# Transformer block with attention, spatial gating and top-4 expert routing

A Trainium2 kernel in raw Bass, and a series of changes to it. Each change is traced through the code, then its result is given.

The kernel runs the dense part of a transformer block first (projections, attention, spatial gating, output projection, second norm, router) and then the experts, one item at a time, followed by overflow items. The sync engine streams weights into the 12 slots of `ring`; each fill raises `arrived[j]`, and from the second expert on a slot is refilled after `chunk_used`, `gu_ready` or `yd_ready` reports that the tensor engine has read it. For each item GPSIMD gathers token rows into `xg`, the tensor engine transposes and multiplies them, the vector and scalar engines form the gated activation and the weighted result in `yrow`, and GPSIMD adds `yrow` into `out_rows`. Explicit semaphores with thresholds computed from the item number order this per-item work.

## The inputs

The reference program's inputs, by name, type and shape:

~~~text
x: float32 [1, 512, 1024]
norm1_g: float32 [1, 1024]
w_in: float32 [1, 1024, 4608]
q_norm_g: float32 [1, 64]
k_norm_g: float32 [1, 64]
rel_bias: float32 [1, 8, 513]
sg_ln_g: float32 [1, 512]
sg_ln_b: float32 [1, 512]
sg_w: float32 [1, 4, 128, 128]
sg_b: float32 [1, 4, 128]
w_branch_a: float32 [1, 512, 1024]
w_branch_b: float32 [1, 512, 1024]
w_out: float32 [1, 1024, 1024]
norm2_g: float32 [1, 1024]
router_w: float32 [1, 1024, 32]
router_b: float32 [1, 32]
w_gate_up: float32 [1, 32, 1024, 2048]
b_gate_up: float32 [1, 32, 2048]
w_down: float32 [1, 32, 1024, 1024]
b_down: float32 [1, 32, 1024]
~~~

## The kernel

This version passes the check below. Parts that the changes do not touch are left out, as marked.

~~~python
from contextlib import ExitStack
import concourse.bass as bass
from concourse import mybir
ALU = mybir.AluOpType
ACT = mybir.ActivationFunctionType
AX_X = mybir.AxisListType.X
F32 = mybir.dt.float32
I32 = mybir.dt.int32
U32 = mybir.dt.uint32
P = 128
SLOTS = 12
CHUNK = 2048
REG = 2048
NEG = -1e30
def block_kernel(nc, x, norm1_g, w_in, q_norm_g, k_norm_g, rel_bias, sg_ln_g, sg_ln_b, sg_w, sg_b,
                 w_branch_a, w_branch_b, w_out, norm2_g, router_w, router_b,
                 w_gate_up, b_gate_up, w_down, b_down, out):
    _, S, D = x.shape
    H, REL = rel_bias.shape[1:]
    DH = q_norm_g.shape[1]
    G = sg_w.shape[1]
    SGW = sg_ln_g.shape[1]
    AW = H * DH
    E = router_w.shape[2]
    FF = w_down.shape[2]
    TOPK = 4
    CLIP = (REL - 1) // 2
    LIMIT, ALPHA, EPS = 7.0, 1.702, 1e-6
    T = S // P
    KD = D // P
    FT = FF // P
    HP = H // 2
    SIZES = (64, 96, 128)
    EXTRA = S * TOPK // P - 1
    PAIRC = 256
    assert T == 4 and KD == 8 and FT == 8 and AW == 512 and SGW == 512 and DH == 64 and G == 4
    UNITS = 8 + 4 + 8 + 8 + 4
    U_BASE, B_BASE, A_BASE, O_BASE = 8, 12, 20, 28
# ... lines 39 to 55 left out
    DENSE = len(chunks)
    SHIFT = SLOTS - DENSE % SLOTS
    def slot(c):
        return (c + SHIFT) % SLOTS
    def uses(c):
        return sum(slot(b) == slot(c) for b in range(c + 1))
    SLOT_USES = [sum(slot(b) == j for b in range(DENSE)) for j in range(SLOTS)]
    def in_chunk(n):
        return [c for c, (kind, _, _) in enumerate(chunks) if kind == "in"][n]
    UNIT_CHUNK = {}
# ... lines 66 to 71 left out
    BRANCH_CHUNK = {(kind, half): [c for c, (k, _, _) in enumerate(chunks) if k == kind][half]
                    for kind in "ab" for half in range(2)}
    h2_rows = nc.dram_tensor("h2_rows", (S, D), F32, kind="Internal").ap()
    rel_rows = nc.dram_tensor("rel_rows", (H, 5 * P), F32, kind="Internal").ap()
# ... lines 76 to 79 left out
    with ExitStack() as ctx:
        def sb(name, shape, dt=F32):
            return ctx.enter_context(nc.sbuf_tensor(name, shape, dt))
        def sem(name):
            return ctx.enter_context(nc.semaphore(name))
        ring = sb("ring", [P, SLOTS, CHUNK])
        work = sb("work", [P, 13 * REG])
        def region(r, off, n):
            return work[:, r * REG + off:r * REG + off + n]
# ... lines 89 to 118 left out
        TE = T * E
# ... lines 120 to 168 left out
        N_AT, XE_AT, XB_AT, NX_AT = 0, E + 1, E + 1 + EXTRA + 1, E + 1 + 2 * (EXTRA + 1)
        PJ = ctx.enter_context(nc.psum_tensor("PJ", [P, 2, 1024], F32))
        SBK = ctx.enter_context(nc.psum_tensor("SBK", [P, 2, 512], F32))
        TT = ctx.enter_context(nc.psum_tensor("TT", [P, 1024], F32))
        PT, PV = TT[:, 0:512], TT[:, 512:1024]
        YD = SBK[:, :, :].rearrange("p b n -> p (b n)")
# ... lines 175 to 207 left out
        hot_ready, plan_there, plan_ready = sem("hot_ready"), sem("plan_there"), sem("plan_ready")
        gathered, xg_turned, xT_ready = sem("gathered"), sem("xg_turned"), sem("xT_ready")
        gu_ready, chunk_used, g_ready, s_ready, hh_ready = (sem(n) for n in
            ("gu_ready", "chunk_used", "g_ready", "s_ready", "hh_ready"))
        yd_ready, yT_ready, y_turned, y_ready, scattered = (sem(n) for n in
            ("yd_ready", "yT_ready", "y_turned", "y_ready", "scattered"))
        dve_chain, act_chain, pool_chain = sem("dve_chain"), sem("act_chain"), sem("pool_chain")
        def free_before(u):
            return u // 2
        def by_rows(eng, count, body):
            with eng.If(count < SIZES[0] + 1):
                body(SIZES[0])
            with eng.Else():
                with eng.If(count < SIZES[1] + 1):
                    body(SIZES[1])
                with eng.Else():
                    body(SIZES[2])
                eng.nop()
        def settle(eng):
            eng.wait_ge(routed, 1)
        def load(eng, at, most):
            return eng.value_load(table[0:1, bass.ds(at, 1)], min_val=0, max_val=most)
        block = ctx.enter_context(nc.Block())
        @block.sync
        def _(sp):
            for t in range(T):
                sp.dma_start(xin[:, t, :], x_rows[t * P:(t + 1) * P, :]).then_inc(x_in[t], 16)
            for c, (kind, col, _) in enumerate(chunks):
                if c >= SLOTS:
                    sp.wait_ge(unit_ready, chunks[c - SLOTS][2])
                if kind == "in":
                    src, n = w_in[0, :, col:col + PAIRC], PAIRC
                elif kind == "o":
                    src, n = w_out[0, :, col:col + PAIRC], PAIRC
                else:
                    src, n = (w_branch_a if kind == "a" else w_branch_b)[0, :, col:col + 512], 512
                sp.dma_start(ring[:, slot(c), :].rearrange("p (k n) -> p k n", n=n),
                             src.rearrange("(k p) n -> p k n", p=P)).then_inc(arrived[slot(c)], 16)
            def used(i, j):
                if j in (KD - 1, SLOTS - 1):
                    sp.wait_ge(gu_ready if j < KD else yd_ready, i * 2 + 2)
                else:
                    sp.wait_ge(chunk_used, i * (SLOTS - 2) + (j + 1 if j < KD else j))
            def expert_chunk(e, j):
                if j < KD:
                    sp.dma_start(ring[:, j, :], gu_rows[bass.ds(e * D + j * P, P), :]).then_inc(arrived[j], 16)
                else:
                    sp.dma_start(ring[:, j, :].rearrange("p (c n) -> p c n", c=2),
                                 down_rows[bass.ds(e * FF + (j - KD) * 2 * P, 2 * P), :]
                                 .rearrange("(c p) n -> p c n", p=P)).then_inc(arrived[j], 16)
            for j in range(SLOTS):
                sp.wait_ge(unit_ready, chunks[DENSE - SLOTS + j][2])
                expert_chunk(0, j)
            for t in range(T):
                sp.wait_ge(h2_ready, t + 1)
                sp.dma_start(h2_rows[t * P:(t + 1) * P, :], h2[:, t, :]).then_inc(h2_stored, 16)
                sp.dma_start(out_rows[t * P:(t + 1) * P, :], x2[:, t, :]).then_inc(out_stored, 16)
            with sp.Fori(1, E) as i:
                for j in range(SLOTS):
                    used(i - 1, j)
                    expert_chunk(i, j)
            sp.wait_ge(routed, 1)
            n_extra = load(sp, NX_AT, EXTRA)
            with sp.Fori(0, EXTRA) as b:
                with sp.If(b < n_extra):
                    e = load(sp, b + XE_AT, E - 1)
                    for j in range(SLOTS):
                        used(b + (E - 1), j)
                        expert_chunk(e, j)
                with sp.Else():
                    sp.nop()
        @block.gpsimd
        def _(pool):
            made = [0]
            def link(ins):
                made[0] += 1
                ins.then_inc(pool_made, 1)
                pool.wait_ge(pool_made, made[0])
            pool.dma_start(ln_g, sg_ln_g[0:1, :].to_broadcast([P, SGW])).then_inc(ln_in, 16)
            pool.dma_start(ln_b, sg_ln_b[0:1, :].to_broadcast([P, SGW])).then_inc(ln_in, 16)
            pool.dma_start(sgb.rearrange("p g n -> p (g n)"),
                           sg_b.rearrange("l g n -> l (g n)").to_broadcast([P, SGW])).then_inc(ln_in, 16)
            link(nc.gpsimd.memset(ident[:], 0.0))
            link(nc.gpsimd.memset(ones[:], 1.0))
            link(nc.gpsimd.affine_select(out=ident[:], in_=ident[:], compare_op=ALU.not_equal, fill=1.0,
                                         base=0, pattern=[[-1, P]], channel_multiplier=1))
            link(nc.gpsimd.affine_select(out=before_m[:], in_=ones[:], compare_op=ALU.is_gt, fill=0.0,
                                         base=0, pattern=[[1, P]], channel_multiplier=-1))
            link(nc.gpsimd.iota(tokn[:], pattern=[[P, T]], base=0, channel_multiplier=1,
                                allow_small_or_imprecise_dtypes=True))
            pool.wait_ge(sgw_in, 16)
            nc.gpsimd.affine_select(out=sgw_rows, in_=sgw_rows, compare_op=ALU.is_ge, fill=0.0, base=0,
                                    pattern=[[0, G], [-1, P]], channel_multiplier=1).then_inc(sgw_masked, 1)
            pool.wait_ge(rel_stored, 16)
            pool.wait_ge(wT_ready, 1)
            for h in range(H):
                if h >= 2:
                    pool.wait_ge(smax_ready, T * (h - 1))
                src = bass.AP(rel_rows.tensor, h * 5 * P, [[1, P], [1, 4 * P]])
                pool.dma_start(relM[:, h % 2, :], src).then_inc(relM_in, 16)
                pool.wait_ge(relM_in, 16 * (h + 1))
                nc.gpsimd.memset(relM[0:64, h % 2, 0:64], NEG).then_inc(relM_ready, 1)
            pool.wait_ge(unit_ready, A_BASE)
            link(nc.gpsimd.iota(iota_s, pattern=[[1, S]], base=0, channel_multiplier=0,
                                allow_small_or_imprecise_dtypes=True))
            pool.dma_start(g2, norm2_g[0:1, :].to_broadcast([P, D])).then_inc(late_in, 16)
            pool.dma_start(rw, router_w[0].rearrange("(k p) e -> p k e", p=P)).then_inc(late_in, 16)
            pool.wait_ge(unit_ready, O_BASE)
            for t in range(T):
                pool.dma_start(x2[:, t, :], x_rows[t * P:(t + 1) * P, :]).then_inc(x_again, 16)
            link(nc.gpsimd.memset(xg, 0.0))
            pool.wait_ge(unit_ready, UNITS)
            link(nc.gpsimd.iota(iota_e, pattern=[[1, E]], base=0, channel_multiplier=0,
                                allow_small_or_imprecise_dtypes=True))
            pool.dma_start(rb_all, router_b[0:1, :].to_broadcast([P, E])).then_inc(late_in, 16)
            pool.wait_ge(h2_stored, 16 * T)
            pool.wait_ge(out_stored, 16 * T)
            pool.wait_ge(routed, 1)
            def gather(n, item):
                def go(rows_):
                    nc.gpsimd.indirect_dma_start(
                        out=xg[0:rows_, :], out_offset=None, in_=h2_rows[:, :],
                        in_offset=bass.IndirectOffsetOnAxis(ap=plan_i[0:rows_, 0:1], axis=0)).then_inc(gathered, 16)
                pool.wait_ge(plan_ready, item + 1)
                pool.wait_ge(xg_turned, item)
                settle(pool)
                by_rows(pool, n, go)
            def scatter(n, item, first=False):
                def go(rows_):
                    nc.gpsimd.indirect_dma_start(
                        out=out_rows[:, :], out_offset=bass.IndirectOffsetOnAxis(ap=plan_i[0:rows_, 1:2], axis=0),
                        in_=yrow[0:rows_, :], in_offset=None, compute_op=ALU.add).then_inc(scattered, 16)
                pool.wait_ge(y_ready, item + 1)
                if not first:
                    pool.wait_ge(scattered, item * 16)
                settle(pool)
                by_rows(pool, n, go)
            gather(load(pool, N_AT, S), 0)
            gather(load(pool, N_AT + 1, S), 1)
            scatter(load(pool, N_AT, S), 0, first=True)
            with pool.Fori(1, E) as i:
                n, nn = load(pool, i + N_AT, S), load(pool, i + (N_AT + 1), S)
                gather(nn, i + 1)
                scatter(n, i)
            n_extra = load(pool, NX_AT, EXTRA)
            with pool.Fori(0, EXTRA) as b:
                with pool.If(b < n_extra):
                    pool.wait_ge(plan_ready, b + (E + 2))
                    pool.wait_ge(xg_turned, b + (E + 1))
                    settle(pool)
                    nc.gpsimd.indirect_dma_start(
                        out=xg, out_offset=None, in_=h2_rows[:, :],
                        in_offset=bass.IndirectOffsetOnAxis(ap=plan_i[:, 0:1], axis=0)).then_inc(gathered, 16)
                    pool.wait_ge(y_ready, b + (E + 1))
                    pool.wait_ge(scattered, b * 16 + E * 16)
                    settle(pool)
                    nc.gpsimd.indirect_dma_start(
                        out=out_rows[:, :], out_offset=bass.IndirectOffsetOnAxis(ap=plan_i[:, 1:2], axis=0),
                        in_=yrow, in_offset=None, compute_op=ALU.add).then_inc(scattered, 16)
                with pool.Else():
                    pool.nop()
            pool.wait_ge(gathered, n_extra * 16 + (E + 1) * 16)
            pool.wait_ge(scattered, n_extra * 16 + E * 16)
        @block.scalar
        def _(act):
            made = [0]
            def link(ins):
                made[0] += 1
                ins.then_inc(act_chain, 1)
                act.wait_ge(act_chain, made[0])
            act.dma_start(rows[0:KD, :], norm1_g.rearrange("l (k p) -> (l k) p", p=P)).then_inc(rows_in, 16)
            for r, g in ((KD, q_norm_g), (KD + 1, k_norm_g)):
                for half in range(2):
                    act.dma_start(rows[r:r + 1, half * DH:(half + 1) * DH], g[0:1, :]).then_inc(rows_in, 16)
            act.dma_start(sgw_rows, sg_w[0].rearrange("g t s -> t g s")).then_inc(sgw_in, 16)
            act.dma_start(rel_in[0:H, :], rel_bias[0]).then_inc(rel_in_s, 16)
            act.dma_start(bias_rows[:, 0:4, :], b_gate_up.rearrange("l e (m p) -> (l e m) p", p=P)
                          .rearrange("(c r) p -> r c p", r=P)).then_inc(bias_in, 16)
            act.dma_start(bias_rows[:, 4:6, :], b_down.rearrange("l e (m p) -> (l e m) p", p=P)
                          .rearrange("(c r) p -> r c p", r=P)).then_inc(bias_in, 16)
            act.wait_ge(cols_ready, 1)
            for t in range(T):
                act.wait_ge(x_in[t], 16)
                if t:
                    act.wait_ge(x_sq, t)
                nc.scalar.activation(scratch, xin[:, t, :], ACT.Square,
                                     accum_out=stat[:, t:t + 1]).then_inc(x_sq, 1)
            act.wait_ge(x_sq, T)
            link(nc.scalar.activation(rstd[:, 0:T], stat[:, 0:T], ACT.Sqrt, bias=eps[:, 0:1], scale=1.0 / D))
            act.wait_ge(rel_ready, 1)
            act.dma_start(rel_rows[:, :], rel_out[0:H, :]).then_inc(rel_stored, 16)
            act.wait_ge(bias_turned, 1)
            nc.scalar.activation(biasT[:], TT[:, 0:768], ACT.Copy).then_inc(bias_ready, 1)
            act.wait_ge(sgw_turned, 1)
            act.wait_ge(ln_in, 48)
            nc.scalar.activation(wT, SBK[:, 1, :].rearrange("p (g n) -> p g n", g=G), ACT.Copy).then_inc(wT_ready, 1)
            for u in range(4):
                act.wait_ge(unit_ready, u + 1)
                if u:
                    act.wait_ge(qk_var, u)
                else:
                    act.wait_ge(xs_ready, T)
                nc.scalar.activation(scratch, PJ[:, u % 2, :], ACT.Square).then_inc(qk_sq, 1)
                act.wait_ge(qk_var, u + 1)
                if u:
                    act.wait_ge(unit_free[(u - 1) % 2], (u - 1) // 2 + 1)
                nc.scalar.activation(rstd[:, 0:16], stat[:, 0:16], ACT.Sqrt, bias=eps[:, 0:1],
                                     scale=1.0 / DH).then_inc(qk_std, 1)
            for u in (4, 5):
                act.wait_ge(unit_ready, u + 1)
                nc.scalar.activation(vv[:, :, (u - 4) * PAIRC:(u - 3) * PAIRC],
                                     PJ[:, u % 2, :].rearrange("p (t n) -> p t n", t=T),
                                     ACT.Copy).then_inc(unit_free[u % 2], 1)
            for u in (6, 7):
                act.wait_ge(unit_ready, u + 1)
                nc.scalar.activation(vn[:, :, (u - 6) * PAIRC:(u - 5) * PAIRC],
                                     PJ[:, u % 2, :].rearrange("p (t n) -> p t n", t=T),
                                     ACT.Gelu_apprx_tanh).then_inc(unit_free[u % 2], 1)
            for u in range(U_BASE, B_BASE):
                act.wait_ge(unit_ready, u + 1)
                nc.scalar.activation(uT[:, u - U_BASE, :], PJ[:, u % 2, 0:512],
                                     ACT.Gelu_apprx_tanh).then_inc(unit_free[u % 2], 1)
            for c in range(2):
                act.wait_ge(vc_ready, c + 1)
                if c:
                    act.wait_ge(v_var, c)
                nc.scalar.activation(scratch, vn[:, :, c * PAIRC:(c + 1) * PAIRC], ACT.Square).then_inc(vc_sq, 1)
                act.wait_ge(v_var, c + 1)
                nc.scalar.activation(rstd[:, 8 * c:8 * c + 8], stat[:, 8 * c:8 * c + 8], ACT.Sqrt, bias=eps[:, 0:1],
                                     scale=1.0 / P).then_inc(v_std, 1)
            def attend(s):
                if s < T * H:
                    a, n = s, (s % T + 1) * P
                    act.wait_ge(smax_ready, a + 1)
                    if a >= 2:
                        act.wait_ge(probs_turned, a - 1)
                    nc.scalar.activation(prow[:, a % 2, 0:n], srow[:, a % 2, 0:n], ACT.Exp,
                                         bias=nmax[:, a % 2:a % 2 + 1],
                                         accum_out=ssum[:, a % 2:a % 2 + 1]).then_inc(exp_ready, 1)
                if 2 <= s < T * H + 2:
                    a, n = s - 2, ((s - 2) % T + 1) * P
                    act.wait_ge(probs_turned, a + 1)
                    if a >= 2:
# ... lines 451 to 456 left out
            def open_gate(u):
                n = u - B_BASE
                act.wait_ge(unit_ready, u + 1)
                if n >= 2:
                    act.wait_ge(merged_ready, n - 1)
                nc.scalar.activation(gate[:, n % 2, :], PJ[:, u % 2, 0:512], ACT.Sigmoid).then_inc(gate_ready, 1)
# ... lines 463 to 487 left out
            def turned_in(item):
                act.wait_ge(xg_turned, item + 1)
                nc.scalar.activation(xT, TT[:, :].rearrange("p (k n) -> p k n", k=KD), ACT.Copy).then_inc(xT_ready, 1)
            def sigmoids(item):
                def go(n):
                    for half in range(2):
                        ms = slice(4 * half, 4 * half + 4)
                        act.wait_ge(g_ready, item * 2 + (half + 1))
                        nc.scalar.activation(es[:, ms, 0:n], eg[:, ms, 0:n], ACT.Sigmoid,
                                             scale=ALPHA).then_inc(s_ready, 1)
                return go
            def results(item, first=False):
                def go(n):
                    act.wait_ge(y_turned, item + 1)
                    if not first:
                        act.wait_ge(scattered, item * 16)
                    nc.scalar.activation(yrow[0:n, :], TT[0:n, :], ACT.Copy,
                                         scale=plan_w[0:n, 1:2]).then_inc(y_ready, 1)
                return go
            turned_in(0)
            n0 = load(act, N_AT, S)
            by_rows(act, n0, sigmoids(0))
            turned_in(1)
            by_rows(act, n0, results(0, first=True))
            with act.Fori(1, E) as i:
                n = load(act, i + N_AT, S)
                by_rows(act, n, sigmoids(i))
                turned_in(i + 1)
                by_rows(act, n, results(i))
            n_extra = load(act, NX_AT, EXTRA)
            with act.Fori(0, EXTRA) as b:
                with act.If(b < n_extra):
# ... lines 520 to 522 left out
                with act.Else():
                    act.nop()
        @block.vector
        def _(dve):
            made = [0]
            def link(ins):
                made[0] += 1
                ins.then_inc(dve_chain, 1)
                dve.wait_ge(dve_chain, made[0])
            def t_major(ap):
                return ap.rearrange("p (t n) -> p t n", t=T)
# ... lines 534 to 552 left out
            def turned_qk(n):
                dve.wait_ge(qk_turned, n + 1)
                is_k, hp = divmod(n, HP)
                nc.vector.tensor_scalar((kT if is_k else qT)[:, hp, :], SBK[:, n % 2, :],
                                        colT[:, KD + is_k:KD + is_k + 1],
                                        1.0 if is_k else float(DH) ** -0.5, ALU.mult, ALU.mult).then_inc(qk_ready, 1)
# ... lines 559 to 721 left out
            J = EXTRA + 1
# ... lines 723 to 726 left out
            BASE = made[0]
            def plan(e, slots, item, base, at):
                for t in range(T):
                    dve_i = nc.vector.tensor_scalar(onehot[:, t, :], slots, pos[:, t, bass.ds(e, 1)], None, ALU.is_equal)
                    dve_i.then_inc(hot_ready, 1)
                nc.vector.tensor_copy(val_e[:, :, :], vals[:, :, bass.ds(e, 1), :].rearrange("p t o c -> p t (o c)")) \
                    .then_inc(hot_ready, 1)
                dve.wait_ge(plan_there, item + 1)
                nc.vector.tensor_copy(plan_w[:, 0:1], YD[:, 1:2]).then_inc(dve_chain, 1)
                dve.wait_ge(dve_chain, base + at + 1)
                nc.vector.tensor_copy(plan_i[:, 0:1], YD[:, 0:1]).then_inc(plan_ready, 1)
            def take_plan(item, base, at, first=False):
                dve.wait_ge(plan_ready, item + 1)
                if not first:
                    dve.wait_ge(scattered, item * 16)
                nc.vector.tensor_copy(plan_w[:, 1:2], plan_w[:, 0:1]).then_inc(dve_chain, 1)
                nc.vector.tensor_copy(plan_i[:, 1:2], plan_i[:, 0:1]).then_inc(dve_chain, 1)
                dve.wait_ge(dve_chain, base + at + 2)
            def finish(e, item, base, at):
                def go(n):
                    c = at
                    def link_(ins):
                        nonlocal c
                        c += 1
                        ins.then_inc(dve_chain, 1)
                        dve.wait_ge(dve_chain, base + c)
                    for half in range(2):
                        ms = slice(4 * half, 4 * half + 4)
                        g_ps = PJ[:, 0, 512 * half:512 * half + 512].rearrange("p (m n) -> p m n", m=4)[:, :, 0:n]
                        u_ps = PJ[:, 1, 512 * half:512 * half + 512].rearrange("p (m n) -> p m n", m=4)[:, :, 0:n]
                        bg = bguT[:, bass.ds(e * (2 * FT) + 4 * half, 4)].unsqueeze(2).to_broadcast([P, 4, n])
                        bu = bguT[:, bass.ds(e * (2 * FT) + (FT + 4 * half), 4)].unsqueeze(2).to_broadcast([P, 4, n])
                        dve.wait_ge(gu_ready, item * 2 + (half + 1))
                        link_(nc.vector.tensor_tensor(eg[:, ms, 0:n], g_ps, bg, ALU.add))
                        nc.vector.tensor_scalar(eg[:, ms, 0:n], eg[:, ms, 0:n], LIMIT, None, ALU.min).then_inc(g_ready, 1)
                        link_(nc.vector.tensor_tensor(eu[:, ms, 0:n], u_ps, bu, ALU.add))
                        link_(nc.vector.tensor_scalar(eu[:, ms, 0:n], eu[:, ms, 0:n], LIMIT, -LIMIT, ALU.min, ALU.max))
                        dve.wait_ge(g_ready, item * 2 + (half + 1))
                        link_(nc.vector.scalar_tensor_tensor(eu[:, ms, 0:n], eu[:, ms, 0:n], 1.0, eg[:, ms, 0:n],
                                                             ALU.add, ALU.mult))
                        dve.wait_ge(s_ready, item * 2 + (half + 1))
                        nc.vector.tensor_tensor(hh[:, ms, 0:n], eu[:, ms, 0:n], es[:, ms, 0:n], ALU.mult).then_inc(hh_ready, 1)
                    for half in range(2):
                        ms = slice(4 * half, 4 * half + 4)
                        y_ps = YD[:, 512 * half:512 * half + 512].rearrange("p (m n) -> p m n", m=4)[:, :, 0:n]
                        bd = bdT[:, bass.ds(e * KD + 4 * half, 4)].unsqueeze(2).to_broadcast([P, 4, n])
                        dve.wait_ge(yd_ready, item * 2 + (half + 1))
                        nc.vector.tensor_tensor(yT[:, ms, 0:n], y_ps, bd, ALU.add).then_inc(yT_ready, 1)
                    assert c - at == 8
                return go
            first_slots = iota_s[:, 0:P]
            plan(0, first_slots, 0, BASE, 0)
            take_plan(0, BASE, 1, first=True)
            dve.wait_ge(gathered, 16)
            plan(1, first_slots, 1, BASE, 3)
            by_rows(dve, load(dve, N_AT, S), finish(0, 0, BASE, 4))
            B1, STEP = BASE + 12, 11
            with dve.Fori(1, E) as i:
# ... lines 785 to 787 left out
                plan(i + 1, first_slots, i + 1, base, 2)
                by_rows(dve, load(dve, i + N_AT, S), finish(i, i, base, 3))
            B2 = B1 + (E - 1) * STEP
            n_extra = load(dve, NX_AT, EXTRA)
            with dve.Fori(0, EXTRA) as b:
                with dve.If(b < n_extra):
                    e = load(dve, b + XE_AT, E - 1)
                    nb = load(dve, b + XB_AT, 3)
                    base = b * STEP + B2
                    dve.wait_ge(scattered, b * 16 + E * 16)
# ... lines 798 to 804 left out
                with dve.Else():
                    dve.nop()
        @block.tensor
        def _(pe):
            mm = nc.tensor.matmul
            def have(c):
                pe.wait_ge(arrived[slot(c)], 16 * uses(c))
            def wchunk(c, n):
                return ring[:, slot(c), :].rearrange("p (k n) -> p k n", n=n)
# ... lines 814 to 832 left out
            def start_unit(u):
                have(UNIT_CHUNK[u])
                if u >= 2:
                    pe.wait_ge(unit_free[u % 2], free_before(u))
            def by_tokens(u, lhs):
                if u < O_BASE + 2:
                    start_unit(u)
                else:
                    have(UNIT_CHUNK[u])
                    pe.wait_ge(x2_ready, u - O_BASE - 1)
                w = wchunk(UNIT_CHUNK[u], PAIRC)
                for t in range(T):
                    for k in range(KD):
                        last = mm(PJ[:, u % 2, t * PAIRC:(t + 1) * PAIRC], lhs[:, k, t * P:(t + 1) * P], w[:, k, :],
                                  start=(k == 0), stop=(k == KD - 1))
                last.then_inc(unit_ready, 1)
            def turn_qk(n):
                is_k, hp = divmod(n, HP)
                if n >= 2:
                    pe.wait_ge(qk_ready, n - 1)
                for t in range(T):
                    last = nc.tensor.transpose(SBK[:, n % 2, t * P:(t + 1) * P],
                                               qk_rows[is_k][:, t, hp * P:(hp + 1) * P], ident[:])
                last.then_inc(qk_turned, 1)
# ... lines 857 to 865 left out
            def by_features(u, m, ks):
                w = wchunk(UNIT_CHUNK[u], PAIRC)
                for k in ks:
                    last = mm(PJ[:, u % 2, 0:512], w[:, k, (m % 2) * P:(m % 2 + 1) * P], hT[:, k, :],
                              start=(k == 0), stop=(k == KD - 1))
                return last
            def branch(u, kind, m, ks, lhs):
                c = BRANCH_CHUNK[(kind, m // 4)]
                have(c)
                w = wchunk(c, 512)
                for k in ks:
                    last = mm(PJ[:, u % 2, 512:1024], w[:, k, (m % 4) * P:(m % 4 + 1) * P], lhs[:, k, :],
                              start=(k == 0), stop=(k == 3))
                return last
# ... lines 880 to 885 left out
            for g in range(G):
                if g >= 2:
                    pe.wait_ge(sgu_ready, g - 1)
                for n in range(T):
                    last = mm(SBK[:, g % 2, n * P:(n + 1) * P], vn[:, n, g * P:(g + 1) * P], wT[:, g, :],
                              start=True, stop=True)
                last.then_inc(mixed, 1)
            def attend(s):
                if s < T * H:
# ... lines 895 to 898 left out
                    mm(SBK[:, s % 2, 0:(t + 1) * P], qT[rows_, h // 2, t * P:(t + 1) * P], kT[rows_, h // 2, 0:(t + 1) * P],
                       start=True, stop=True).then_inc(scores_ready, 1)
                if 2 <= s < T * H + 2:
                    a = s - 2
# ... lines 903 to 935 left out
                attend(4 * m + 3)
            for m in range(KD):
                u = A_BASE + m
                start_unit(u)
                if m == 0:
                    for s in range(3):
                        by_features(u, m, range(3 * s, min(3 * s + 3, KD)))
                        attend(T * H + s)
                    pe.wait_ge(attn_ready, HP)
                else:
                    by_features(u, m, range(KD))
                branch(u, "a", m, range(4), qT).then_inc(unit_ready, 1)
            pe.wait_ge(merged_ready, 2 * KD)
            for c in range(4):
                by_tokens(O_BASE + c, merged)
            pe.wait_ge(x2_ready, 4)
            for t in range(T):
                pe.wait_ge(h2_ready, t + 1)
                if t >= 2:
                    pe.wait_ge(h2T_ready, t - 1)
                for k in range(KD):
                    last = nc.tensor.transpose(PJ[:, t % 2, k * P:(k + 1) * P], h2[:, t, k * P:(k + 1) * P], ident[:])
                last.then_inc(h2_turned, 1)
            pe.wait_ge(late_in, 48)
            for t in range(T):
                pe.wait_ge(h2T_ready, t + 1)
                for k in range(KD):
                    last = mm(SBK[:, 0, t * E:(t + 1) * E], h2T[:, k, t * P:(t + 1) * P], rw[:, k, :],
                              start=(k == 0), stop=(k == KD - 1))
            last.then_inc(logits_ready, 1)
            pe.wait_ge(chosen_ready, 1)
            for t in range(T):
                for s in range(t + 1):
                    mm(SBK[:, 1, t * E:(t + 1) * E], before_m[:] if s == t else ones[:], chosen[:, s, :],
                       start=(s == 0), stop=(s == t))
            for t in range(T):
                mm(SBK[:, 1, TE:TE + E], ones[:], chosen[:, t, :], start=(t == 0), stop=(t == T - 1))
            for t in range(T):
                last = mm(SBK[0:E, 1, TE + E:TE + E + 1], chosen[:, t, :], ones[:, 0:1], start=(t == 0), stop=(t == T - 1))
            last.then_inc(counted, 1)
            pe.wait_ge(extra_cols, 1)
            mm(SBK[0:E, 0, 0:1], before_m[0:E, 0:E], col_nb, start=True, stop=True).then_inc(extra_base, 1)
            pe.wait_ge(extra_hot, 1)
            J = EXTRA + 1
            for b in range(3):
                mm(SBK[0:1, 0, 16:16 + J], col_eb[:, 0:1], oh_x[:, b, :], start=(b == 0), stop=(b == 2))
            for b in range(3):
                for again in range(b + 1):
                    mm(SBK[0:1, 0, 32:32 + J], col_eb[:, 1:2], oh_x[:, b, :], start=(b == 0), stop=(b == 2 and again == b))
            mm(SBK[0:1, 0, 48:49], col_eb[:, 1:2], col_nb, start=True, stop=True).then_inc(extra_ready, 1)
            pe.wait_ge(routed, 1)
            def plan(item):
                pe.wait_ge(hot_ready, item * (T + 1) + (T + 1))
                for t in range(T):
                    last = mm(YD[:, 0:2], onehot[:, t, :], val_e[:, t, :], start=(t == 0), stop=(t == T - 1))
                last.then_inc(plan_there, 1)
            def turn_in(item):
                pe.wait_ge(gathered, item * 16 + 16)
                for k in range(KD):
                    last = nc.tensor.transpose(TT[:, k * P:(k + 1) * P], xg[:, k * P:(k + 1) * P], ident[:])
                last.then_inc(xg_turned, 1)
            def arrived_in(j, item):
                pe.wait_ge(arrived[j], item * 16 + 16 * (SLOT_USES[j] + 1))
            def up(item, j, n):
                arrived_in(j, item)
                order = [(w, m) for half in range(2) for w in range(2) for m in range(4 * half, 4 * half + 4)]
                for w, m in order:
                    last = mm(PJ[:, w, m * P:m * P + n], ring[:, j, (w * FT + m) * P:(w * FT + m + 1) * P], xT[:, j, 0:n],
                              start=(j == 0 and m % 4 == 0), stop=(j == KD - 1), skip_group_check=True)
                    if j == KD - 1 and w == 1 and m == 3:
                        last.then_inc(gu_ready, 1)
                if j == KD - 1:
                    last.then_inc(gu_ready, 1)
                else:
                    last.then_inc(chunk_used, 1)
            def first_up(item):
                def go(n):
                    pe.wait_ge(xT_ready, item + 1)
                    up(item, 0, n)
                return go
            def rest_up(item):
                def go(n):
                    for j in range(1, KD):
                        up(item, j, n)
                return go
            def down(item):
                def go(n):
                    for j in range(KD, SLOTS):
                        arrived_in(j, item)
                        if j % 2 == 0:
                            pe.wait_ge(hh_ready, item * 2 + (1 + (j - KD) // 2))
                        f = 2 * (j - KD)
                        for m in range(KD):
                            for c in range(2):
                                last = mm(YD[:, m * P:m * P + n],
                                          ring[:, j, c * D + m * P:c * D + (m + 1) * P], hh[:, f + c, 0:n],
                                          start=(f + c == 0 and m % 4 == 0), stop=(f + c == FT - 1),
                                          skip_group_check=True)
                            if j == SLOTS - 1 and m % 4 == 3:
                                last.then_inc(yd_ready, 1)
                        if j < SLOTS - 1:
                            last.then_inc(chunk_used, 1)
                    for m in range(KD):
                        if m % 4 == 0:
                            pe.wait_ge(yT_ready, item * 2 + (1 + m // 4))
                            settle(pe)
                        last = nc.tensor.transpose(TT[0:n, m * P:(m + 1) * P], yT[:, m, 0:n], ident[:])
                    last.then_inc(y_turned, 1)
                return go
            plan(0)
            turn_in(0)
            n0 = load(pe, N_AT, S)
            by_rows(pe, n0, first_up(0))
            plan(1)
            by_rows(pe, n0, rest_up(0))
            turn_in(1)
            pe.wait_ge(xT_ready, 2)
            by_rows(pe, n0, down(0))
            with pe.Fori(1, E) as i:
                n = load(pe, i + N_AT, S)
                by_rows(pe, n, first_up(i))
                plan(i + 1)
                by_rows(pe, n, rest_up(i))
                pe.wait_ge(y_ready, i)
                turn_in(i + 1)
                pe.wait_ge(xT_ready, i + 2)
                by_rows(pe, n, down(i))
            n_extra = load(pe, NX_AT, EXTRA)
            with pe.Fori(0, EXTRA) as b:
                with pe.If(b < n_extra):
                    plan(b + (E + 1))
                    pe.wait_ge(y_ready, b + E)
                    turn_in(b + (E + 1))
                    pe.wait_ge(xT_ready, b + (E + 2))
                    for j in range(KD):
                        up(b + E, j, P)
                    down(b + E)(P)
                with pe.Else():
                    pe.nop()
_INS = ['x', 'norm1_g', 'w_in', 'q_norm_g', 'k_norm_g', 'rel_bias', 'sg_ln_g', 'sg_ln_b', 'sg_w', 'sg_b',
        'w_branch_a', 'w_branch_b', 'w_out', 'norm2_g', 'router_w', 'router_b',
        'w_gate_up', 'b_gate_up', 'w_down', 'b_down']
def kernel(**inputs):
    import numpy as _np
    import concourse.bacc as _bacc
    from concourse import mybir as _mybir
    from concourse.bass_utils import run_bass_kernel_spmd as _run
    nc = _bacc.Bacc("TRN2", target_bir_lowering=False, num_devices=1)
    arrays, args = {}, []
    for name in _INS:
        a = _np.ascontiguousarray(inputs[name])
        arrays[f"in_{name}_dram"] = a
        args.append(nc.dram_tensor(f"in_{name}_dram", a.shape, _mybir.dt.from_np(a.dtype), kind="ExternalInput").ap())
    shape = inputs['x'].shape
    args.append(nc.dram_tensor("out_0_dram", shape, _mybir.dt.from_np(_np.dtype('float32')), kind="ExternalOutput").ap())
    block_kernel(nc, *args)
    r = _run(nc, [arrays], core_ids=[0])
    return r.results[0]["out_0_dram"]
~~~

## The check

Each version is built for the chip and then run in the instruction-level simulator with its race detector on. The run must end, and the outputs must be finite and agree with the reference within bounds. A version can fail by a data race (a PSUM bank conflict among them), a semaphore race, a deadlock, NaN or inf, wrong values, a read of memory that it has not written, or a refusal by the build. The simulator fills memory that was never written with NaN and refuses most reads of bytes that still belong to an earlier tile.

## Change 1, to the kernel above

~~~diff
--- before.py
+++ after.py
@@ -1048,6 +1048,7 @@
             by_rows(pe, n0, first_up(0))
             plan(1)
             by_rows(pe, n0, rest_up(0))
+            pe.nop().then_inc(chunk_used, 1)
             turn_in(1)
             pe.wait_ge(xT_ready, 2)
             by_rows(pe, n0, down(0))
~~~

The change adds a tensor-engine `nop` that increments `chunk_used` by one between `rest_up(0)` and `turn_in(1)`. Two things are to be checked: whether `used(0, 8)` releases `ring` slot 8 only after `down(0)` has read it, and whether the thresholds `i * (SLOTS - 2) + ...` match the count of `chunk_used` for later items.

`up` increments `chunk_used` for chunks 0 to 6 and `down` for slots 8, 9 and 10, which is 10 per item, the `SLOTS - 2` of `used`. `used(0, 8)` waits for 8. With the nop the count is 7 + 1 = 8 before `down(0)` starts, so slot 8 can be refilled unread.

For later items the count runs one ahead. Item 0 ends at 11, and `used(1, 0)` waits for 1 * 10 + 1 = 11, with no increment from `first_up(1)` in it.

The increment itself breaks sooner. By the PSUM page of the Trainium skill, an increment on a nop can fire while earlier matmuls are in flight. Between `first_up(0)` and this nop stand the `hot_ready` wait of `plan(1)` and the `arrived` waits of `rest_up(0)`; none needs chunk 0 finished. SP's `used(0, 0)`, waiting for 1, can be met by chunk 0's last matmul or by the nop, and in the second case slot 0 may be overwritten before it has been read. This comes first, because the same increment precedes the slot 8 refill that it releases.

Verdict: it fails with a semaphore race.

Result: the version failed with a semaphore race.

~~~text
SemaphoreRace: PE (I-4290) increments semaphore 193:chunk_used from 7 to 8 and is not ordered after SP (I-5652)'s wait for it >= 1, which can be met by PE (I-3896) (incremented it to 1) and also by this update: on hardware the wait may pass after either.
~~~

## Change 2, to the kernel above

~~~diff
--- before.py
+++ after.py
@@ -1051,6 +1051,7 @@
             turn_in(1)
             pe.wait_ge(xT_ready, 2)
             by_rows(pe, n0, down(0))
+            pe.nop().then_inc(chunk_used, 1)
             with pe.Fori(1, E) as i:
                 n = load(pe, i + N_AT, S)
                 by_rows(pe, n, first_up(i))
~~~

The change adds a tensor-engine `nop` that increments `chunk_used` by one after `down(0)` and before the loop over the remaining experts. Two things are to be checked: whether the count of `chunk_used` on entering the loop agrees with the `i * (SLOTS - 2)` term in `used`, and whether `used(1, 0)` releases `ring` slot 0 only after `first_up(1)` has read it.

For item 0 `up` increments `chunk_used` 7 times, for chunks 0 to 6, and `down` 3 times, for slots 8, 9 and 10. The sum, 10, is one step of `i * (SLOTS - 2)`. The nop follows the transposes of `down(0)`, which wait for `yT_ready` at 2; the vector engine raises that after `yd_ready`, whose matmuls come after all ten increments. The nop therefore turns 10 into 11, and the loop is entered one count above the term.

On SP's trip i = 2, `used(1, 0)` waits for 1 * 10 + 1 = 11. Item 0 and the nop already supply it, before `first_up(1)` has passed `arrived_in(0, 1)`. The only fill of slot 0 for an expert that PE has waited for by then is the one of `arrived_in(0, 0)`. SP may start `expert_chunk(2, 0)` into `ring[:, 0, :]` while `expert_chunk(1, 0)` is still writing there. The DMA page of the Trainium skill states that sharing a queue does not order two DMAs; only the completion semaphore does. Two writes of slot 0 race, and expert 1's weights can be lost.

Verdict: it fails with a data race.

Result: the version failed with a data race.

~~~text
RaceCondition: Single-core race (core 0)
WRITE(ring) without proper synchronization with prior op WRITE(ring) that updates arrived0 to 64, but this WRITE only waited on arrived0 >= 48. Both are SDMA packets (numbered per (queue, engine) ring, over the whole run, in the order their producers registered them): prior is packets on HWDGE queue of SP (qSPDynamicHW) engines 0,1,2,3,4,5,6,7,8,9,10,11,12,13,14,15 (#50 on engine 0); current is packets on HWDGE queue of SP (qSPDynamicHW) engines 0,1,2,3,4,5,6,7,8,9,10,11,12,13,14,15 (#62 on engine 0): same ring (engine 0), but no packet from #50 up to (not including) #62 carries DMB or WB, and [cut]
[cut]
~~~

## Change 3, to the kernel above

~~~diff
--- before.py
+++ after.py
@@ -1048,9 +1048,11 @@
             by_rows(pe, n0, first_up(0))
             plan(1)
             by_rows(pe, n0, rest_up(0))
+            pe.nop().then_inc(chunk_used, 1)
             turn_in(1)
             pe.wait_ge(xT_ready, 2)
             by_rows(pe, n0, down(0))
+            pe.nop().then_inc(chunk_used, 1)
             with pe.Fori(1, E) as i:
                 n = load(pe, i + N_AT, S)
                 by_rows(pe, n, first_up(i))
~~~

The change adds two tensor-engine `nop` instructions that each increment `chunk_used` by one, the first before `turn_in(1)` and the second after `down(0)`. Two things are to be checked: whether `ring` slots 8 to 10 are refilled only after `down(0)` has read them, and whether the `chunk_used` thresholds for items from 1 on are reached only after the corresponding slot has been read.

`used(0, 8)`, `used(0, 9)` and `used(0, 10)` wait for `chunk_used` at 8, 9 and 10. `up` supplies 7 for item 0, and the first nop makes 8 before `down(0)` begins. Slot 8 is thus released unread, and slots 9 and 10 each one chunk early.

With the second nop item 0 ends at 7 + 1 + 3 + 1 = 12. The thresholds of `used(1, 0)` and `used(1, 1)` are 11 and 12, so both pass on counts of item 0 alone.

The first nop already breaks the order before any of these refills. Its increment is made by the sequencer, which waits for the dispatch of earlier matmuls and not for their completion. The waits between `first_up(0)` and it, on `hot_ready` and `arrived`, do not need chunk 0's matmuls finished. SP's `used(0, 0)` waits for 1, and either chunk 0's last matmul or this nop can supply it; in the second case slot 0 may be refilled while it is being read. The slot 8 refill needs this increment first, and the second nop comes later still, so this race on `chunk_used` is met first.

Verdict: it fails with a semaphore race.

Result: the version failed with a semaphore race.

~~~text
SemaphoreRace: PE (I-4290) increments semaphore 193:chunk_used from 7 to 8 and is not ordered after SP (I-5653)'s wait for it >= 1, which can be met by PE (I-3896) (incremented it to 1) and also by this update: on hardware the wait may pass after either.
~~~
